# A change to a kernel

A Trainium2 kernel in raw Bass. Each change is traced through the code before it is run; then its result is given, and at the end why.

## The inputs

From the reference program:

~~~python
D_MODEL = 1024
BATCH = 1
SEQ = 256
DEPTH = 1
DEC_BATCH = 8
DEC_SEQ = 4
PAST_LEN = 2048
PAGE_SIZE = 128
N_META = 16
RW_WIDTH = D_MODEL // 2
RW_HEAD_DIM = 64
RW_HEADS = RW_WIDTH // RW_HEAD_DIM
RW_DECAY_LORA = 64
RW_AAA_LORA = 64
RW_GATE_LORA = 128
RW_GN_EPS = RW_HEAD_DIM * 1e-5
GDN_WIDTH = D_MODEL // 2
GDN_HEAD_DIM = 128
GDN_HEADS = GDN_WIDTH // GDN_HEAD_DIM
GDN_CONV = 4
GDN_CHUNK = 64
GDN_CONV_CH = 3 * GDN_WIDTH
N_GROUPS = 4
EXPERTS_PER_GROUP = 8
N_EXPERTS = N_GROUPS * EXPERTS_PER_GROUP
EXPERT_FF = 512
TOP_K_IN_GROUP = 2
RMS_EPS = 1e-6
RW_SIZES = (RW_WIDTH, RW_WIDTH, RW_WIDTH, RW_DECAY_LORA, RW_AAA_LORA, RW_GATE_LORA)
RW_COLS = sum(RW_SIZES)
GDN_COLS = 4 * GDN_WIDTH + 2 * GDN_HEADS
IN_COLS = RW_COLS + GDN_COLS + 2 * D_MODEL
kernel_name = 'hybrid_rwkv7_gdn_hmoe_step'
~~~

The reference program's inputs, by name, type and shape:

~~~text
x_prompt: float32 [1, 256, 1024]
x_sample: float32 [8, 4, 1024]
state_shift: float32 [1, 8, 1024]
state_wkv: float32 [1, 8, 8, 64, 64]
state_conv: float32 [1, 8, 3, 1536]
state_gdn: float32 [1, 8, 4, 128, 128]
meta_tokens: float32 [16, 1024]
norm1_w: float32 [1, 1024]
w_in: float32 [1, 1024, 5896]
mu_shift: float32 [1, 1792]
rw_w0: float32 [1, 512]
rw_w2: float32 [1, 64, 512]
rw_a0: float32 [1, 512]
rw_a2: float32 [1, 64, 512]
rw_g2: float32 [1, 128, 512]
rw_k_k: float32 [1, 512]
rw_k_a: float32 [1, 512]
rw_r_k: float32 [1, 8, 64]
rw_lnx_w: float32 [1, 512]
rw_lnx_b: float32 [1, 512]
gdn_conv_w: float32 [1, 4, 1536]
gdn_A_log: float32 [1, 4]
gdn_dt_bias: float32 [1, 4]
gdn_norm_w: float32 [1, 128]
w_oA: float32 [1, 512, 1024]
w_oB: float32 [1, 512, 1024]
w_o: float32 [1, 1024, 1024]
norm2_w: float32 [1, 1024]
router_g: float32 [1, 1024, 4]
router_g_b: float32 [1, 4]
router_e: float32 [1, 1024, 32]
router_e_b: float32 [1, 32]
moe_w_gate: float32 [1, 32, 1024, 512]
moe_w_up: float32 [1, 32, 1024, 512]
moe_w_down: float32 [1, 32, 512, 1024]
norm_f_w: float32 [1024]
~~~

## The kernel

This version passes the check below. Parts that the changes do not touch are left out, as marked.

~~~python
from contextlib import ExitStack
import numpy as np
import concourse.bass as bass
from concourse import mybir
F32 = mybir.dt.float32
I32 = mybir.dt.int32
ACT = mybir.ActivationFunctionType
ALU = mybir.AluOpType
AX = mybir.AxisListType
P = 128
D = 1024
KD = D // P
NSEQ, TSEQ, META, SEQ = 8, 4, 16, 256
C = 64
COL_META, COL_S, COL_P = 16, 32, 64
N = COL_P + SEQ
NC = N // C
M = N - COL_S
RW_T, QKV_T, Z_T = 14, 12, 4
IN_T = RW_T + QKV_T + Z_T
HR, HG = 8, 4
T4 = 4
# ... lines 23 to 28 stand in the diff
CONVN = XC - 3
class Cols:
    def __init__(self):
        self.at, self.width = {}, 0
    def add(self, name, n):
# ... lines 34 to 36 left out
for _name, _n in (("ident", P), ("ones", P), ("blockones", P), ("center", P), ("sum_r", T4 * 8),
                  ("spread_r", T4 * P), ("sum_g", 8 * 8), ("spread_g", 8 * P), ("gmask0", P),
                  ("gmask1", P), ("incl", N), ("strict", N), ("low", LEVELS * C), ("up", LEVELS * C),
# ... lines 40 to 42 left out
PAR = Cols()
# ... lines 44 to 48 left out
def constants():
# ... lines 50 to 63 left out
    spread = np.broadcast_to((h[:, None, None] == h[None, :, None]), (8, 8, P))
    put("spread_g", spread)
    put("spread_g", spread, 32)
    seq = np.full(C, -1)
# ... lines 68 to 81 left out
    put("seq", np.tile(seq[:, None] == np.arange(NSEQ + 1)[None], (2, 1)))
# ... lines 83 to 94 left out
def build(nc, dram):
    ctx = ExitStack()
    with ctx:
# ... lines 98 to 103 left out
        def K(name):
            return cst[:, CST.at[name][0]:CST.at[name][1]]
        def W(name):
            return par[:, PAR.at[name][0]:PAR.at[name][1]]
        def spread(ap, n):
            return ap.unsqueeze(len(ap.shape)).to_broadcast([*ap.shape, n])
# ... lines 110 to 130 left out
            def take(self, *shape):
                v = at(self.pos, *shape)
                self.pos += int(np.prod(shape))
                return v
# ... lines 135 to 139 left out
        xc = [r.take(XC) for _ in range(2)]
        conv_acc = [r.take(CONVN) for _ in range(2)]
# ... lines 142 to 149 left out
        AR = r.take(T4, NC, 2, C)
# ... lines 151 to 153 left out
        SV = r.take(NC, HR * C)
        BKt = r.take(NC, T4, P)
        PTs = r.take(T4, NC + NSEQ)
# ... lines 157 to 164 left out
        SVm = [r.take(HR * C) for _ in range(2)]
        STr = r.take(T4, P)
# ... lines 167 to 172 left out
        SW = at(proj_at, NSEQ, T4, P)
        assert NSEQ * T4 * P <= RW_T * N
        r = Region(work_at)
        KQ = r.take(HG, NC, 2, C)
        qdec = r.take(HG, N)
        eGb = r.take(HG, N)
# ... lines 179 to 181 left out
        QKD = r.take(NC, HG, C)
        sqg = at(r.pos, 8, N)
        kdec = r.take(NC, HG, P)
        bV = r.take(NC, HG, P)
# ... lines 186 to 192 stand in the diff
        rows = r.take(N)
        srow = r.take(N)
        cols = r.take(NC, P)
# ... lines 196 to 199 left out
        wg_ring = [r.take(2, KD, P) for _ in range(2)]
        wo_ring = [r.take(2, T4, P) for _ in range(2)]
        wf_ring = [r.take(KD, P) for _ in range(2)]
# ... lines 203 to 244 left out
        bank = [ctx.enter_context(nc.psum_tensor(f"bank{i}", [P, 512], F32)) for i in range(8)]
        def bk(i, *shape):
            v = bank[i][:, 0:int(np.prod(shape))]
            if len(shape) > 1:
                names = "abcde"[:len(shape)]
                v = v.rearrange(f"p ({' '.join(names)}) -> p {' '.join(names)}", **dict(zip(names, shape)))
            return v
        S = {n: sem(n) for n in (
            "rms_sq", "rms_mm", "rms_root", "head_sq", "head_sum", "head_root", "head_inv", "head_spread",
            "ld_cst", "ld_par", "ld_x", "xn", "x_packed",
            "ld_w0", "ld_w1", "proj_done", "psum_free", "ab_done",
            "shift_step", "zc_done", "lora_in", "lora_mm", "lora_out", "cum", "exps",
            "bonus_in", "bonus_mm", "bk_done", "gram_r",
# ... lines 258 to 286 left out
        before = {}
# ... lines 288 to 307 left out
            def step(ins):
                count[0] += 1
                ins.then_inc(S[name], 1)
                eng.wait_ge(S[name], count[0])
            return step
        halves = [(0, slice(0, C)), (1, slice(C, P))]
        n_stores = 7
        @block.sync
        def _(sp):
# ... lines 317 to 350 left out
            def load_out(i, k):
                one = dram["w_gab"][bass.ds(i, 1)] if not isinstance(i, int) else dram["w_gab"][i:i + 1]
                two = dram["w_oab"][bass.ds(i, 1)] if not isinstance(i, int) else dram["w_oab"][i:i + 1]
# ... lines 354 to 356 left out
            def load_pair(i, part):
                for k in range(2):
                    if part < 2:
                        src = dram["w_gu"][bass.ds(2 * i + k, 1), :, part].rearrange("a p k c -> p (a k) c")
                        dst = wgu[k][:, part]
                    else:
                        src = dram["w_dn"][bass.ds(2 * i + k, 1)].rearrange("a p k c -> p (a k) c")
# ... lines 364 to 384 left out
            def load_by_experts():
                for ld, _ in parts:
                    sp.wait_ge(S[ld], 32)
                for k in range(2):
                    sp.sem_inc(S[f"ld_e{k}"], 16)
                    sp.sem_inc(S[f"ld_d{k}"], 16)
# ... lines 391 to 408 left out
        def _(pe):
# ... lines 410 to 434 left out
            for part in range(3):
                for t in range(T4):
                    if part:
                        pe.wait_ge(S["lora_out"], T4 * (part - 1) + t + 1)
                    lo = slice(t * P, t * P + P)
                    if part == 0:
                        ins = mm(bk(4 + t, N), W("w2a2")[0:C, lo], xw, start=True, stop=True)
                    elif part == 1:
                        ins = mm(bk(4 + t, N), W("w2a2")[C:P, lo], proj[C:P, 12, :], start=True, stop=True)
                    else:
                        ins = mm(bk(4 + t, N), W("g2")[:, lo], sgx, start=True, stop=True)
                    ins.then_inc(S["lora_mm"], 1)
# ... lines 447 to 462 left out
            pe.wait_ge(S["z_dead"], 1)
# ... lines 464 to 475 left out
            for c in range(NC):
                if c >= 2:
                    pe.wait_ge(S["v_sb"], c - 1)
                for t in range(T4):
                    lo = (8 + t) * N + C * c - C
                    last = pe.transpose(bank[c % 2][:, t * P:t * P + P], flat[:, lo:lo + P], K("ident"))
# ... lines 482 to 484 left out
            for c in range(NC):
                if c >= 2:
                    pe.wait_ge(S["bt_sb"], c - 1)
# ... lines 488 to 496 stand in the diff
                            for t in range(n):
# ... lines 498 to 503 stand in the diff
                            pe.wait_ge(S[f"inv_t1s{slot}"], n_levels - n_jobs + level)
                            for t in range(n):
                                if level < levels - 1:
                                    mm(bank[3 * slot + 1][:, t * P:t * P + P], X_T[:, t, :], T1[:, t, :], start=True, stop=True)
                                last = mm(bank[3 * slot + 2][:, t * P:t * P + P], T1[:, t, :], X_T[:, t, :], start=True, stop=True)
                            last.then_inc(S[f"inv_t2{slot}"], 1)
                pe.wait_ge(S["inv_out"], len(jobs_r) + (len(jobs_g) if name == "g" else 0))
# ... lines 511 to 525 stand in the diff
                for t in range(T4):
                    lhs, rhs = (C0r[:, t, 0, :], K("ident")) if c == 0 else (AR[:, t, c, 0, :], STr[:, t, :])
                    mm(bank[0][0:C, t * P:t * P + P], lhs, rhs, start=True, stop=False)
                    for h in (2 * t, 2 * t + 1):
# ... lines 530 to 549 stand in the diff
                    last.then_inc(S["ch_st"], 1)
                if c:
                    pe.wait_ge(S["ch_y_sb"], c)
                for t in range(T4):
                    lhs, rhs = (K("ident"), C0r[:, t, 1, :]) if c == 0 else (STr[:, t, :], AR[:, t, c, 1, :])
                    mm(bank[3][:, t * C:t * C + C], lhs, rhs, start=True, stop=False)
                    for p_, rows_ in halves:
                        h = 2 * t + p_
                        last = mm(bank[3][rows_, t * C:t * C + C], SV[:, c, h * C:h * C + C], GM[:, c, h, C:P],
                                  start=False, stop=True)
                last.then_inc(S["ch_y"], 1)
            pe.wait_ge(S["ch_y_sb"], NC)
            for t in range(T4):
                mm(bk(4 + t, M), K("center"), ty[:, t, COL_S:], start=True, stop=True).then_inc(S["gn_d"], 1)
            pe.wait_ge(S["head_sq"], 2)
            for t in range(T4):
                last = mm(bank[3][0:8, 0:M], sum_r[:, t, :], gn_sqv[:, t, :], start=(t == 0), stop=(t == T4 - 1))
            last.then_inc(S["head_sum"], 1)
            pe.wait_ge(S["head_inv"], 2)
# ... lines 569 to 595 left out
            for c in range(NC):
                for w_ in range(2):
# ... lines 598 to 600 left out
                    for h in range(HG):
                        src = KQ[:, h, c, 0, :] if w_ == 0 else proj[:, 22 + h, c * C:c * C + C]
                        last = pe.transpose(bank[n % 2][0:C, h * P:h * P + P], src, K("ident"))
                    last.then_inc(S["kv_tr"], 1)
            pe.wait_ge(S["d_done"], 1)
            for c in range(NC):
                if c >= 2:
                    pe.wait_ge(S["ga_done"], c - 1)
                for h in range(HG):
                    last = mm(bank[2 + c % 2][0:C, h * P:h * P + P], KQ[:, h, c, 0, :],
                              KQ[:, h, c].rearrange("p a b -> p (a b)"), start=True, stop=True)
                last.then_inc(S["gram_g"], 1)
# ... lines 613 to 625 stand in the diff
                    pe.wait_ge(S["ch_st_sb"], NC + c)
                for h in range(HG):
# ... lines 628 to 657 stand in the diff
                last = mm(bank[0][0:8, 0:M], sum_g[:, h, :], sqg_o[:, h, :], start=(h == 0), stop=(h == HG - 1))
            last.then_inc(S["head_sum"], 1)
            pe.wait_ge(S["head_inv"], 4)
            for h in range(HG):
                mm(bk(4 + h, M), spread_g[0:8, h, :], srow[0:8, 0:M], start=True, stop=True).then_inc(S["head_spread"], 1)
            pe.wait_ge(S["yB"], 1)
            with pe.Fori(0, KD // 2) as i:
                for s in range(2):
                    pe.wait_ge(S[f"ld_wg{s}"], 32 * i + 32)
                    pe.wait_ge(S["op_free"], 2 * i + s + 1)
                    for g in range(2):
                        for k in range(KD):
                            mm(bk(4 * s + g, M), wg_ring[s][:, g, k, :], xnT[:, k, COL_S:], start=(k == 0), stop=(k == KD - 1))
# ... lines 671 to 809 left out
        def _(act):
# ... lines 811 to 816 left out
            act.sem_inc(S["psum_free"], 2)
            act.sem_inc(S["op_free"], 2)
            act.sem_inc(S["silu_done"], 2)
            def evict(first, end):
                with act.Fori(first, end) as i:
                    for s in range(2):
                        act.wait_ge(S["proj_done"], 2 * i + s + 1)
                        A(proj[:, bass.ds(2 * i + s, 1), :], bk(s, 1, N), ACT.Copy).then_inc(S["psum_free"], 1)
            evict(0, SEG[0])
            act.wait_ge(S["ab_done"], 2)
            A(ab_raw[0:4, :], bank[2][0:4, 0:N], ACT.Copy).then_inc(S["ab_sb"], 1)
            A(ab_raw[32:36, :], bank[3][32:36, 0:N], ACT.Copy).then_inc(S["ab_sb"], 1)
# ... lines 829 to 832 left out
            for part, (dst, bias) in enumerate(((tL, "w0"), (ta, "a0"), (tg, None))):
                for t in range(T4):
                    act.wait_ge(S["lora_mm"], T4 * part + t + 1)
                    if bias:
                        ins = A(dst[:, t, :], bk(4 + t, N), ACT.Sigmoid, bias=W(bias)[:, t:t + 1])
                    else:
                        ins = A(dst[:, t, :], bk(4 + t, N)[:, COL_S:], ACT.Copy)
                    ins.then_inc(S["lora_out"], 1)
# ... lines 841 to 849 left out
            for c in range(NC):
                act.wait_ge(S["v_tr"], c + 1)
                A(SV[C:P, c, :], bank[c % 2][C:P, :], ACT.Copy).then_inc(S["v_sb"], 1)
            for c in range(NC):
                act.wait_ge(S["bt_tr"], c + 1)
                A(BKt[:, c].rearrange("p a b -> p (a b)"), bank[c % 2][:, :], ACT.Copy).then_inc(S["bt_sb"], 1)
            def silu_conv(n):
                act.wait_ge(S["conv_done"], n + 1)
                cv, dst = conv_acc[n % 2], proj[:, RW_T + n, :]
                A(dst[:, COL_S:COL_P].rearrange("p (b t) -> p b t", t=TSEQ),
                  cv[:, 0:7 * NSEQ].rearrange("p (b t) -> p b t", t=7)[:, :, 0:TSEQ], ACT.Silu)
                A(dst[:, COL_META:COL_S], cv[:, 56:56 + META], ACT.Silu)
                A(dst[:, COL_P:], cv[:, 56 + META:], ACT.Silu).then_inc(S["silu_done"], 1)
            def invert(name):
                n_conv = 0
                for two in rounds(name):
                    for slot, _, _, (src, _, n, _, A_T, _, _, _) in two:
# ... lines 867 to 886 stand in the diff
            invert("r")
            act.wait_ge(S["s0_mm"], 1)
            c0 = bk(6, T4, 2, C)
            for x in range(2):
                step(A(C0r[:, :, x, COL_S:], c0[:, :, x, COL_S:], ACT.Copy))
            act.wait_ge(S["sv_zero"], 3)
            act.sem_inc(S["s0_sb"], 1)
            for c in range(NC):
                act.wait_ge(S["ch_rhs"], c + 1)
                A(Rs[0:C, :], bank[0][0:C, :], ACT.Copy).then_inc(S["ch_rhs_sb"], 1)
                act.wait_ge(S["ch_sa"], c + 1)
                A(SV[0:C, c, :], bank[1][0:C, :], ACT.Copy).then_inc(S["ch_sa_sb"], 1)
                act.wait_ge(S["ch_y"], c + 1)
                A(ty[:, :, c * C:c * C + C], bk(3, T4, C), ACT.Copy).then_inc(S["ch_y_sb"], 1)
            for t in range(T4):
                act.wait_ge(S["gn_in"], t + 1)
                ins = A(gn_sqv[:, t, :], ty[:, t, COL_S:], ACT.Square)
            ins.then_inc(S["head_sq"], 1)
            act.wait_ge(S["head_sum"], 2)
            A(small_r[0:8, 0:M], bank[3][0:8, 0:M], ACT.Sqrt, bias=K("gn_eps")[0:8], scale=1.0 / C).then_inc(S["head_root"], 1)
            A(proj[:, RW_T + QKV_T:, :], proj[:, RW_T + QKV_T:, :], ACT.Silu).then_inc(S["z_done"], 1)
            act.wait_ge(S["rwkv_over"], 1)
            act.wait_ge(S["ab_rows"], 1)
            act.wait_ge(S["silu_done"], QKV_T + 2)
# ... lines 911 to 919 left out
            for h in range(HG):
                act.wait_ge(S["g_bc"], 3 * h + 3)
                A(eGb[:, h, :], bk(6, N), ACT.Copy).then_inc(S["g_bc_act"], 1)
# ... lines 923 to 933 left out
            act.wait_ge(S["s0_mm"], 2)
            c0 = bk(6, HG, 2, C)
            step(A(C0g[:, :, 0, COL_S:], c0[:, :, 0, COL_S:], ACT.Copy))
            act.sem_inc(S["s0_k"], 1)
            act.wait_ge(S["sv_zero"], 5)
# ... lines 939 to 945 stand in the diff
            A(sqg_o, oT[:, :, COL_S:], ACT.Square).then_inc(S["head_sq"], 1)
            act.wait_ge(S["head_sum"], 4)
            A(srow[0:8, 0:M], bank[0][0:8, 0:M], ACT.Sqrt, bias=K("eps")[0:8], scale=1.0 / P).then_inc(S["head_root"], 1)
# ... lines 949 to 964 left out
            def dense():
                act.wait_ge(S["gt_tr"], 1)
                A(gateT[0:E, :], bank[7][0:E, 0:3 * P], ACT.Copy).then_inc(S["gateT"], 1)
# ... lines 968 to 974 left out
            def sparse():
                for n in range(6):
                    act.wait_ge(S["xt_tr"], n + 1)
                    A(xtok[:, n // 2, n % 2 * 512:n % 2 * 512 + 512], bank[n % 4][:, :], ACT.Copy).then_inc(S["xtok"], 1)
                def take(i):
                    act.wait_ge(S["sp_gather"], i + 1)
                    for half in range(2):
                        ins = A(xe[:, 4 * half:4 * half + 4, :].rearrange("p k c -> p (k c)"), bank[2 + half][:, :], ACT.Copy)
                    ins.then_inc(S["xe"], 1)
                def pair(i):
# ... lines 985 to 988 left out
                    A(hidT.rearrange("p k c -> p (k c)"), bank[0][:, :], ACT.Copy).then_inc(S["hidT"], 1)
                    act.wait_ge(S["sp_selT"], i + 1)
                    A(selT[:, :], bk(1, 3 * P), ACT.Copy).then_inc(S["selT"], 1)
                    act.wait_ge(S["sp_dn"], i + 1)
                    for half in range(2):
                        ins = A(ye[:, half * 512:half * 512 + 512], bank[4 + half][:, :], ACT.Copy)
                    ins.then_inc(S["sp_ye"], 1)
# ... lines 996 to 1010 left out
        def _(pool):
# ... lines 1012 to 1016 left out
            with pool.Fori(0, QKV_T // 2) as i:
                for s in range(2):
                    n = 2 * i + s
                    pool.wait_ge(S["xc_used"], n + 1)
                    seqs = xc[s][:, 0:7 * NSEQ].rearrange("p (b t) -> p b t", t=7)
                    src = proj[:, bass.ds(n + RW_T, 1), :]
# ... lines 1023 to 1031 left out
                    for d_, s_ in cps:
                        ins = nc.gpsimd.tensor_copy(d_, s_)
                        ins.then_inc(S["xc_step"], 1)
                    pool.wait_ge(S["xc_step"], 12 * i + 6 * s + 6)
                    pool.sem_inc(S["xc_ready"], 1)
        @block.vector
        def _(dve):
            V = nc.vector
            step = own(dve, "dve_own")
            TT, TS, STT, CP = V.tensor_tensor, V.tensor_scalar, V.scalar_tensor_tensor, V.tensor_copy
            step(V.memset(xc[0][:, 56:59], 0.0))
            step(V.memset(xc[1][:, 56:59], 0.0))
            dve.sem_inc(S["xc_init"], 2)
            dve.sem_inc(S["xc_used"], 2)
            dve.sem_inc(S["gu_free"], 2)
            dve.sem_inc(S["acc"], 2)
# ... lines 1048 to 1055 left out
            CP(xnT[:, :, 0:NSEQ], xT[:, :, 0:NSEQ]).then_inc(S["xn"], 1)
# ... lines 1057 to 1059 left out
            dve.sem_inc(S["x_packed"], 1)
            step(V.memset(row_tmp[:, 0:1], 0.0))
            with dve.Fori(0, RW_T) as i:
# ... lines 1063 to 1066 left out
                TT(row_tmp[:, COL_S:COL_P:TSEQ], z[:, 0:NSEQ], z[:, COL_S:COL_P:TSEQ], ALU.subtract).then_inc(S["shift_step"], 1)
# ... lines 1068 to 1070 left out
                STT(z, row_tmp[:, :], W("mu")[:, bass.ds(i, 1)], z, ALU.mult, ALU.add).then_inc(S["shift_step"], 1)
                dve.wait_ge(S["shift_step"], 4 * i + 4)
            dve.sem_inc(S["zc_done"], 1)
# ... lines 1074 to 1105 left out
            TT(t2[:, :, :], t2[:, :, :], spread(W("r_k"), N), ALU.mult).then_inc(S["bonus_in"], 1)
# ... lines 1107 to 1110 left out
            dve.sem_inc(S["z_dead"], 1)
# ... lines 1112 to 1117 left out
            for x in range(2):
# ... lines 1119 to 1121 left out
                v = BK[:, :, 0, x, COL_META:COL_S]
                last = TT(v, v, PTs[:, :, 0:1].to_broadcast([P, T4, META]), ALU.mult)
            step(last)
            dve.sem_inc(S["bar_done"], 1)
            V.memset(SV[0:C], 0.0).then_inc(S["sv_zero"], 1)
            dve.wait_ge(S["v_sb"], NC)
            for p_, rows_ in halves:
                last = V.memset(SW[rows_, :, :, (1 - p_) * C:(2 - p_) * C], 0.0)
            step(last)
            dve.sem_inc(S["z_dead"], 1)
# ... lines 1132 to 1153 stand in the diff
                n_conv, n_out = 0, 0 if name == "r" else len(jobs_r)
                for two in rounds(name):
                    if n_out:
                        dve.wait_ge(S["inv_out"], n_out)
                    n_out += len(two)
                    for slot, n_jobs, n_levels, (_, _, n, _, A_T, X, _, X_T) in two:
                        dve.wait_ge(S[f"inv_at{slot}"], n_jobs + 1)
# ... lines 1161 to 1167 stand in the diff
                            m_low, m_up = over(low[:, level, :], 2 * n), over(up[:, level, :], 2 * n)
                            if level == 0:
                                dve.wait_ge(S[f"inv_t1{slot}"], n_levels + 1)
                                V.copy_predicated(halved(X, n), m_low, bk(3 * slot, HR, C)[:, 0:2 * n, :])\
                                    .then_inc(S[f"inv_upd{slot}"], 1)
                                continue
                            dve.wait_ge(S[f"inv_t2{slot}"], n_levels - n_jobs + level)
                            if level < levels - 1:
# ... lines 1176 to 1183 stand in the diff
                step(V.memset(a, 0.0))
# ... lines 1185 to 1214 stand in the diff
                    v = STr[rows_, :, p_ * C:p_ * C + C]
                    last = TT(v, v, spread(PTs[rows_, :, c], C), ALU.mult)
                step(last)
                for p_, rows_ in halves:
                    v = STr[rows_, :, p_ * C:p_ * C + C]
                    last = TT(v, v, bk(2, T4, P)[rows_, :, p_ * C:p_ * C + C], ALU.add)
                last.then_inc(S["ch_st_sb"], 1)
            for t in range(T4):
                dve.wait_ge(S["gn_d"], t + 1)
                CP(ty[:, t, COL_S:], bk(4 + t, M)).then_inc(S["gn_in"], 1)
# ... lines 1225 to 1237 left out
            dve.sem_inc(S["ab_rows"], 1)
# ... lines 1239 to 1242 left out
            V.tensor_tensor_scan(rows[0:4, :], K("carry")[0:4], srow[0:4, :], 0.0, ALU.mult, ALU.add).then_inc(S["g_cum"], 1)
# ... lines 1244 to 1254 left out
            dve.sem_inc(S["g_kd"], 1)
            for h in range(HG):
                dve.wait_ge(S["g_bc"], 3 * h + 2)
                CP(Dincl[0:C, h, :], bank[4][0:C, 0:N]).then_inc(S["g_bc_dve"], 1)
# ... lines 1259 to 1265 left out
            TS(Dincl[0:C], Dincl[0:C], 0.0, None, ALU.min).then_inc(S["d_arg"], 1)
            STT(cols[0:C, :, 96:100], cols[0:C, :, 32:36], -1.0, ecols[0:C, :, 0:4], ALU.mult, ALU.mult).then_inc(S["ecol2"], 1)
# ... lines 1268 to 1272 left out
            dve.wait_ge(S["silu_done"], QKV_T + 2)
            for t in range(8):
                dve.wait_ge(S["head_spread"], 2 * T4 + t + 1)
                src = proj[:, RW_T + t, :].rearrange("p (c s) -> p c s", s=C)
                ps = bk(1 + t % 2, NC, C)
                if t < 4:
                    ins = STT(KQ[:, t, :, 1, :], src, float(P ** -0.5), ps, ALU.mult, ALU.mult)
                else:
                    ins = TT(KQ[:, t - 4, :, 0, :], src, ps, ALU.mult)
                ins.then_inc(S["kq_done"], 1)
# ... lines 1283 to 1288 left out
            for c in range(NC):
                for w_ in range(2):
                    n = 2 * c + w_
                    dve.wait_ge(S["kv_tr"], n + 1)
                    col = ecols[0:C, c, 4:8] if w_ == 0 else cols[0:C, c, 32:36]
                    TT((kdec, bV)[w_][0:C, c], bk(n % 2, HG, P)[0:C], spread(col, P), ALU.mult).then_inc(S["kv_sb"], 1)
            for c in range(NC):
# ... lines 1296 to 1298 left out
                TT(QKD[0:C, c], ps[:, :, 1, :], Dincl[0:C, :, c * C:c * C + C], ALU.mult).then_inc(S["ga_done"], 1)
            V.memset(C0g[:, :, :, 0:COL_S], 0.0).then_inc(S["sv_zero"], 1)
            dve.wait_ge(S["ga_done"], NC)
# ... lines 1302 to 1327 stand in the diff
                step(TT(Sg, Sg, eGb[:, :, lo:lo + 1].to_broadcast([P, HG, P]), ALU.mult))
                TT(Sg, Sg, bk(2, HG, P), ALU.add).then_inc(S["ch_st_sb"], 1)
            dve.wait_ge(S["head_root"], 4)
            V.reciprocal(srow[0:8, 0:M], srow[0:8, 0:M]).then_inc(S["head_inv"], 1)
            dve.wait_ge(S["z_done"], 1)
            for h in range(HG):
                dve.wait_ge(S["head_spread"], 2 * T4 + 8 + h + 1)
                o = oT[:, h, COL_S:]
                step(STT(o, o, W("gdn_norm"), bk(4 + h, M), ALU.mult, ALU.mult))
            TT(yB[:, :, :], oT[:, :, COL_S:], proj[:, RW_T + QKV_T:, COL_S:], ALU.mult).then_inc(S["yB"], 1)
            with dve.Fori(0, KD // 2) as i:
                for s in range(2):
# ... lines 1340 to 1344 left out
                    TT(merged[:, bass.ds(n, 1), :], sgA[s].unsqueeze(1), sgB[s].unsqueeze(1), ALU.add).then_inc(S["op_merge"], 1)
                    dve.wait_ge(S["op_merge"], n + 1)
                    dve.sem_inc(S["op_free"], 1)
            with dve.Fori(0, KD // 2) as i:
                for s in range(2):
                    n = 2 * i + s
                    dve.wait_ge(S["fin_mm"], n + 1)
                    TT(hT[:, bass.ds(n, 1), :], xT[:, bass.ds(n, 1), COL_S:], bk(s, 1, M), ALU.add).then_inc(S["h_done"], 1)
                    dve.wait_ge(S["h_done"], n + 1)
                    dve.sem_inc(S["op_free"], 1)
# ... lines 1355 to 1384 left out
            dve.sem_inc(S["rt_sum"], 1)
# ... lines 1386 to 1407 left out
            TS(flag, flag_f, CAP + 0.5, None, ALU.is_gt).then_inc(S["flag"], 1)
            CP(acc, hT).then_inc(S["acc_init"], 1)
            dve.wait_ge(S["acc_init"], 1)
            def dense():
                dve.wait_ge(S["gateT"], 1)
                for s in range(2):
                    TS(gsel[s][0:E], gateT[0:E, 0:M], K("ident")[0:E, s:s + 1], None, ALU.mult).then_inc(S["gsel"], 1)
                with dve.Fori(0, E // 2) as i:
                    for s in range(2):
                        e = 2 * i + s
                        dve.wait_ge(S["gb_mm"], e + 1)
                        for f in range(4):
# ... lines 1420 to 1424 left out
                            dve.sem_inc(S["gu_free"], 1)
# ... lines 1426 to 1431 left out
            def sparse():
                dve.sem_inc(S["sp_acc"], 2)
                def select(i):
                    for s in range(2):
                        ins = TT(sel[:, :, s, :], over(K("iota"), 3),
                                 slot[:, :, bass.ds(2 * i + s, 1)].to_broadcast([P, 3, CAP]), ALU.is_equal)
                    ins.then_inc(S["sp_sel"], 1)
                def weigh(i):
                    for s in range(2):
                        ins = TT(selG[:, :, s, :], sel[:, :, s, :],
                                 gate[:, :, bass.ds(2 * i + s, 1)].to_broadcast([P, 3, CAP]), ALU.mult)
                    ins.then_inc(S["sp_selg"], 1)
                def add(i):
# ... lines 1445 to 1493 left out
def kernel(**inputs):
# ... lines 1495 to 1503 left out
    def put(name, a, row=0):
        a = a.reshape(a.shape[0], -1)
        lo = PAR.at[name][0]
# ... lines 1507 to 1540 left out
    for name, shape in SHAPES.items():
        arrays[name] = np.ascontiguousarray(arrays[name])
        assert arrays[name].shape == shape, (name, arrays[name].shape, shape)
        dram[name] = nc.dram_tensor(name, shape, F32, kind="ExternalInput").ap()
    for name, shape in OUT_SHAPES.items():
        dram[name] = nc.dram_tensor(name, shape, F32, kind="ExternalOutput").ap()
# ... lines 1547 to 1556 left out
~~~

## The check

Each version is built for the chip and then run in the instruction-level simulator with its race detector on. The run must end, and the outputs must be finite and agree with the reference within bounds. A version can fail by a data race, a semaphore race, a deadlock, NaN or inf, wrong values, a read of memory that it has not written, or a refusal by the build. The simulator fills memory that was never written with NaN and refuses most reads of bytes that still belong to an earlier tile.

## Change 1, to the kernel above

~~~diff
--- before.py
+++ after.py
@@ -23,6 +23,7 @@
 G, EG, E, FF = 4, 8, 32, 512
 LEVELS = 6
 SEG = (RW_T // 2, 9, 11, 13)
+TAPS = 3
 CAP = 64
 E2 = E + 4
 XC = 7 * NSEQ + 3 + META + SEQ
@@ -186,7 +187,7 @@
         XTg = r.take(NC, HG, C)
         invXg, invTg = ([r.take(T4, P) for _ in range(2)] for _ in range(2))
         Rg = r.take(HG, P)
-        VN = r.take(HG * P)
+        VNs = [r.take(HG * P) for _ in range(2)]
         VNm = [r.take(HG * P) for _ in range(2)]
         Sg = r.take(HG, P)
         C0g = r.take(HG, 2, C)
@@ -488,9 +489,22 @@
                 for t in range(T4):
                     last = pe.transpose(bank[c % 2][:, t * P:t * P + P], BK[:, t, c].rearrange("p a b -> p (a b)"), K("ident"))
                 last.then_inc(S["bt_tr"], 1)
+            def start_states(name, b):
+                r, lo = name == "r", COL_S + TSEQ * b
+                c0 = bk(6, T4, 2, C)
+                if b == 0:
+                    pe.wait_ge(S["ld_sw"], 32 if r else 48)
+                    pe.wait_ge(S["z_dead"], 2)
+                for t in range(T4):
+                    src = AR[:, t, 0, :, lo:lo + TSEQ] if r else KQ[:, t, 0, :, lo:lo + TSEQ]
+                    last = mm(c0[:, t, :, lo:lo + TSEQ], SW[:, b, t, :], src, start=True, stop=True)
+                if b == NSEQ - 1:
+                    last.then_inc(S["s0_mm"], 1)
             def invert(name):
+                done = 0
                 for two in rounds(name):
-                    for level in range(LEVELS):
+                    last_round = len(two) == 1
+                    for level in range(max(j[3][3] for j in two)):
                         now = [j for j in two if level < j[3][3]]
                         for slot, n_jobs, n_levels, (_, _, n, levels, A_T, X, T1, X_T) in now:
                             pe.wait_ge(S[f"inv_upd{slot}"], n_levels + n_jobs + level + 1)
@@ -498,6 +512,10 @@
                                 rhs = K("ident") if level == 0 else X[:, t, :]
                                 last = mm(bank[3 * slot][:, t * P:t * P + P], A_T[:, t, :], rhs, start=True, stop=True)
                             last.then_inc(S[f"inv_t1{slot}"], 1)
+                        if last_round:
+                            for b in range(done, min(done + 2, NSEQ)):
+                                start_states(name, b)
+                            done = min(done + 2, NSEQ)
                         if level == 0:
                             continue
                         for slot, n_jobs, n_levels, (_, _, n, levels, A_T, X, T1, X_T) in now:
@@ -511,15 +529,19 @@
             pe.wait_ge(S["gm_done"], 2 * NC)
             pe.wait_ge(S["bt_sb"], NC)
             invert("r")
-            pe.wait_ge(S["ld_sw"], 32)
-            pe.wait_ge(S["z_dead"], 2)
-            c0 = bk(6, T4, 2, C)
-            for b in range(NSEQ):
-                lo = COL_S + TSEQ * b
+            pe.wait_ge(S["s0_sb"], 1)
+            def sample_state(name, n):
+                k = n + (0 if name == "r" else NSEQ + 1)
+                pe.wait_ge(S["svm"], k + 1)
+                if n >= 3:
+                    pe.wait_ge(S["sm_sb"], n - 2 + (0 if name == "r" else NSEQ))
                 for t in range(T4):
-                    last = mm(c0[:, t, :, lo:lo + TSEQ], SW[:, b, t, :], AR[:, t, 0, :, lo:lo + TSEQ], start=True, stop=True)
-            last.then_inc(S["s0_mm"], 1)
-            pe.wait_ge(S["s0_sb"], 1)
+                    lo = slice(t * P, t * P + P)
+                    if name == "r":
+                        last = mm(bank[4 + n % 2][:, lo], BKt[:, 0, t, :], SVm[n % 2][:, lo], start=True, stop=True)
+                    else:
+                        last = mm(bank[4 + n % 2][:, lo], kdec[0:C, 0, t, :], VNm[n % 2][0:C, lo], start=True, stop=True)
+                last.then_inc(S["sm_mm"], 1)
             for c in range(NC):
                 if c:
                     pe.wait_ge(S["ch_st_sb"], c)
@@ -530,20 +552,17 @@
                         last = mm(bank[0][0:C, h * C:h * C + C], GM[:, c, h, 0:C], SV[:, c, h * C:h * C + C],
                                   start=False, stop=(h % 2 == 1))
                 last.then_inc(S["ch_rhs"], 1)
+                if c:
+                    sample_state("r", 2 * c - 1)
                 pe.wait_ge(S["ch_rhs_sb"], c + 1)
                 for h in range(HR):
                     last = mm(bank[1][0:C, h * C:h * C + C], XTr[0:C, c, h, :], Rs[0:C, h * C:h * C + C], start=True, stop=True)
                 last.then_inc(S["ch_sa"], 1)
+                if c:
+                    sample_state("r", 2 * c)
                 pe.wait_ge(S["ch_sa_sb"], c + 1)
                 if c == 0:
-                    for b in range(NSEQ + 1):
-                        pe.wait_ge(S["svm"], b + 1)
-                        if b >= 2:
-                            pe.wait_ge(S["sm_sb"], b - 1)
-                        for t in range(T4):
-                            last = mm(bank[4 + b % 2][:, t * P:t * P + P], BKt[:, 0, t, :], SVm[b % 2][:, t * P:t * P + P],
-                                      start=True, stop=True)
-                        last.then_inc(S["sm_mm"], 1)
+                    sample_state("r", 0)
                 else:
                     for t in range(T4):
                         last = mm(bank[2][:, t * P:t * P + P], BKt[:, c, t, :], SV[:, c, t * P:t * P + P], start=True, stop=True)
@@ -613,13 +632,6 @@
             pe.wait_ge(S["ga_done"], NC)
             pe.wait_ge(S["kv_sb"], 2 * NC)
             invert("g")
-            pe.wait_ge(S["ld_sw"], 48)
-            c0 = bk(6, HG, 2, C)
-            for b in range(NSEQ):
-                lo = COL_S + TSEQ * b
-                for h in range(HG):
-                    last = mm(c0[:, h, :, lo:lo + TSEQ], SW[:, b, h, :], KQ[:, h, 0, :, lo:lo + TSEQ], start=True, stop=True)
-            last.then_inc(S["s0_mm"], 1)
             pe.wait_ge(S["s0_sb"], 2)
             for c in range(NC):
                 if c:
@@ -628,30 +640,27 @@
                     lhs, rhs = (C0g[:, h, 0, :], K("ident")) if c == 0 else (KQ[:, h, c, 0, :], Sg[:, h, :])
                     last = mm(bank[0][0:C, h * P:h * P + P], lhs, rhs, start=True, stop=True)
                 last.then_inc(S["ch_rhs"], 1)
+                if c:
+                    sample_state("g", 2 * c - 1)
                 pe.wait_ge(S["ch_rhs_sb"], NC + c + 1)
                 for h in range(HG):
                     last = mm(bank[1][0:C, h * P:h * P + P], XTg[0:C, c, h, :], Rg[0:C, h, :], start=True, stop=True)
                 last.then_inc(S["ch_sa"], 1)
+                if c:
+                    sample_state("g", 2 * c)
                 pe.wait_ge(S["ch_sa_sb"], NC + c + 1)
                 if c == 0:
-                    for b in range(NSEQ + 1):
-                        pe.wait_ge(S["svm"], NSEQ + 1 + b + 1)
-                        if b >= 2:
-                            pe.wait_ge(S["sm_sb"], NSEQ + b - 1)
-                        for h in range(HG):
-                            last = mm(bank[4 + b % 2][:, h * P:h * P + P], kdec[0:C, 0, h, :], VNm[b % 2][0:C, h * P:h * P + P],
-                                      start=True, stop=True)
-                        last.then_inc(S["sm_mm"], 1)
+                    sample_state("g", 0)
                 else:
                     for h in range(HG):
-                        last = mm(bank[2][:, h * P:h * P + P], kdec[0:C, c, h, :], VN[0:C, h * P:h * P + P], start=True, stop=True)
+                        last = mm(bank[2][:, h * P:h * P + P], kdec[0:C, c, h, :], VNs[c > 0][0:C, h * P:h * P + P], start=True, stop=True)
                     last.then_inc(S["ch_st"], 1)
                 if c:
                     pe.wait_ge(S["ch_y_sb"], NC + c)
                 for h in range(HG):
                     lhs, rhs = (K("ident"), C0g[:, h, 1, :]) if c == 0 else (Sg[:, h, :], qdec[:, h, c * C:c * C + C])
                     mm(bank[3][:, h * C:h * C + C], lhs, rhs, start=True, stop=False)
-                    last = mm(bank[3][:, h * C:h * C + C], VN[0:C, h * P:h * P + P], QKD[0:C, c, h, :], start=False, stop=True)
+                    last = mm(bank[3][:, h * C:h * C + C], VNs[c > 0][0:C, h * P:h * P + P], QKD[0:C, c, h, :], start=False, stop=True)
                 last.then_inc(S["ch_y"], 1)
             pe.wait_ge(S["head_sq"], 4)
             for h in range(HG):
@@ -867,20 +876,26 @@
                         for odd in range(2):
                             ins = A(blocks(A_T, odd, n), heads(src, odd), ACT.Copy)
                         ins.then_inc(S[f"inv_at{slot}"], 1)
-                    for level in range(LEVELS):
-                        if name == "r" and 0 < n_conv <= QKV_T:
-                            silu_conv(n_conv - 1)
-                        n_conv += 1
+                    for level in range(max(j[3][3] for j in two)):
                         for slot, n_jobs, n_levels, (_, _, n, levels, _, _, T1, _) in two:
                             if 0 < level < levels:
                                 act.wait_ge(S[f"inv_t1{slot}"], n_levels + level + 1)
                                 A(T1[:, 0:n].rearrange("p a b -> p (a b)"), bank[3 * slot][:, 0:n * P], ACT.Copy)\
                                     .then_inc(S[f"inv_t1s{slot}"], 1)
+                        if name == "r":
+                            for tile in range(QKV_T):
+                                if (4 * tile + 3) // TAPS == n_conv - 1:
+                                    silu_conv(tile)
+                        n_conv += 1
                     for slot, n_jobs, n_levels, (_, dst, n, levels, _, _, _, X_T) in two:
                         act.wait_ge(S[f"inv_upd{slot}"], n_levels + n_jobs + levels + 1)
                         for odd in range(2):
                             ins = A(heads(dst, odd), blocks(X_T, odd, n), ACT.Copy)
                         ins.then_inc(S["inv_out"], 1)
+                if name == "r":
+                    for tile in range(QKV_T):
+                        if (4 * tile + 3) // TAPS >= n_conv - 1:
+                            silu_conv(tile)
             act.wait_ge(S["gm_done"], 2 * NC)
             act.wait_ge(S["at_zero"], 1)
             nc.scalar.preload_act_table(ACT.Silu)
@@ -939,7 +954,7 @@
             act.sem_inc(S["s0_sb"], 1)
             for c in range(NC):
                 act.wait_ge(S["ch_sa"], NC + c + 1)
-                A(VN[0:C, :], bank[1][0:C, :], ACT.Copy).then_inc(S["ch_sa_sb"], 1)
+                A(VNs[c > 0][0:C, :], bank[1][0:C, :], ACT.Copy).then_inc(S["ch_sa_sb"], 1)
                 act.wait_ge(S["ch_y"], NC + c + 1)
                 A(oT[:, :, c * C:c * C + C], bk(3, HG, C), ACT.Copy).then_inc(S["ch_y_sb"], 1)
             act.wait_ge(S["ch_y_sb"], 2 * NC)
@@ -1132,22 +1147,20 @@
             V.memset(C0r[:, :, :, 0:COL_S], 0.0).then_inc(S["sv_zero"], 1)
             V.memset(STr, 0.0).then_inc(S["sv_zero"], 1)
             cw = W("conv").rearrange("p (q j) -> p q j", q=QKV_T)
-            def convolve(n):
-                dve.wait_ge(S["xc_ready"], n + 1)
-                dve.wait_ge(S["silu_done"], n + 1)
-                for j in range(4):
-                    w_ = cw[:, n, j:j + 1]
-                    x = xc[n % 2][:, j:j + CONVN]
-                    if j == 0:
-                        ins = TS(conv_acc[n % 2], x, w_, None, ALU.mult)
-                    else:
-                        ins = STT(conv_acc[n % 2], x, w_, conv_acc[n % 2], ALU.mult, ALU.add)
-                    if j < 3:
-                        ins.then_inc(S["conv_step"], 1)
-                        dve.wait_ge(S["conv_step"], 3 * n + j + 1)
-                ins.then_inc(S["conv_done"], 1)
-                dve.wait_ge(S["conv_done"], n + 1)
-                dve.sem_inc(S["xc_used"], 1)
+            def convolve(n, j):
+                w_, x, acc_ = cw[:, n, j:j + 1], xc[n % 2][:, j:j + CONVN], conv_acc[n % 2]
+                if j == 0:
+                    dve.wait_ge(S["xc_ready"], n + 1)
+                    dve.wait_ge(S["silu_done"], n + 1)
+                    TS(acc_, x, w_, None, ALU.mult).then_inc(S["conv_step"], 1)
+                elif j < 3:
+                    dve.wait_ge(S["conv_step"], 3 * n + j)
+                    STT(acc_, x, w_, acc_, ALU.mult, ALU.add).then_inc(S["conv_step"], 1)
+                else:
+                    dve.wait_ge(S["conv_step"], 3 * n + 3)
+                    STT(acc_, x, w_, acc_, ALU.mult, ALU.add).then_inc(S["conv_done"], 1)
+                    dve.wait_ge(S["conv_done"], n + 1)
+                    dve.sem_inc(S["xc_used"], 1)
             low = K("low").rearrange("p (l c) -> p l c", l=LEVELS).bitcast(I32)
             up = K("up").rearrange("p (l c) -> p l c", l=LEVELS).bitcast(I32)
             def invert(name):
@@ -1161,7 +1174,7 @@
                         CP(X[:, 0:n, :], over(K("ident"), n))
                         step(CP(X_T[:, 0:n, :], over(K("ident"), n)))
                         V.copy_predicated(halved(X_T, n), over(up[:, 0, :], 2 * n), halved(A_T, n)).then_inc(S[f"inv_upd{slot}"], 1)
-                    for level in range(LEVELS):
+                    for level in range(max(j[3][3] for j in two)):
                         for slot, n_jobs, n_levels, (_, _, n, levels, _, X, _, X_T) in two:
                             if level >= levels:
                                 continue
@@ -1176,8 +1189,9 @@
                                 V.copy_predicated(halved(X, n), m_low, bk(3 * slot + 1, HR, C)[:, 0:2 * n, :])
                             V.copy_predicated(halved(X_T, n), m_up, bk(3 * slot + 2, HR, C)[:, 0:2 * n, :])\
                                 .then_inc(S[f"inv_upd{slot}"], 1)
-                        if name == "r" and n_conv < QKV_T:
-                            convolve(n_conv)
+                        if name == "r":
+                            for tap in range(TAPS * n_conv, min(TAPS * n_conv + TAPS, 4 * QKV_T)):
+                                convolve(tap // 4, tap % 4)
                         n_conv += 1
             dve.wait_ge(S["psum_free"], IN_T + 2)
             for a in invA:
@@ -1185,30 +1199,37 @@
             dve.sem_inc(S["at_zero"], 1)
             dve.wait_ge(S["gm_done"], 2 * NC)
             invert("r")
-            for c in range(NC):
-                if c == 0:
-                    dve.wait_ge(S["ch_sa_sb"], 1)
-                    dve.wait_ge(S["ld_sw"], 32)
-                    dve.wait_ge(S["s0_mm"], 1)
-                    for b in range(NSEQ + 1):
-                        if b >= 2:
-                            dve.wait_ge(S["sm_mm"], b - 1)
-                        TS(SVm[b % 2], SV[:, 0, :], K("seq")[:, b:b + 1], None, ALU.mult).then_inc(S["svm"], 1)
-                        if b < NSEQ:
-                            for p_, rows_ in halves:
-                                v = SW[rows_, b, :, p_ * C:p_ * C + C]
-                                last = TT(v, v, spread(PTs[rows_, :, NC + b], C), ALU.mult)
-                            step(last)
-                        dve.wait_ge(S["sm_mm"], b + 1)
-                        for p_, rows_ in halves:
-                            src = bk(4 + b % 2, T4, P)[rows_, :, p_ * C:p_ * C + C]
-                            if b < NSEQ:
-                                v = SW[rows_, b, :, p_ * C:p_ * C + C]
-                                last = TT(v, v, src, ALU.add)
-                            else:
-                                last = CP(STr[rows_, :, p_ * C:p_ * C + C], src)
-                        last.then_inc(S["sm_sb" if b < NSEQ else "ch_st_sb"], 1)
-                    continue
+            def mask_r(n):
+                b = NSEQ if n == 0 else n - 1
+                if n >= 2:
+                    dve.wait_ge(S["sm_mm"], n - 1)
+                TS(SVm[n % 2], SV[:, 0, :], K("seq")[:, b:b + 1], None, ALU.mult).then_inc(S["svm"], 1)
+            def sample_r(n):
+                b = n - 1
+                for p_, rows_ in halves:
+                    v = SW[rows_, b, :, p_ * C:p_ * C + C]
+                    last = TT(v, v, spread(PTs[rows_, :, NC + b], C), ALU.mult)
+                step(last)
+                dve.wait_ge(S["sm_mm"], n + 1)
+                for p_, rows_ in halves:
+                    v = SW[rows_, b, :, p_ * C:p_ * C + C]
+                    last = TT(v, v, bk(4 + n % 2, T4, P)[rows_, :, p_ * C:p_ * C + C], ALU.add)
+                last.then_inc(S["sm_sb"], 1)
+            dve.wait_ge(S["ch_sa_sb"], 1)
+            mask_r(0)
+            mask_r(1)
+            dve.wait_ge(S["sm_mm"], 1)
+            for p_, rows_ in halves:
+                last = CP(STr[rows_, :, p_ * C:p_ * C + C], bk(4, T4, P)[rows_, :, p_ * C:p_ * C + C])
+            last.then_inc(S["ch_st_sb"], 1)
+            mask_r(2)
+            dve.wait_ge(S["ld_sw"], 32)
+            dve.wait_ge(S["s0_mm"], 1)
+            for c in range(1, NC):
+                for n in (2 * c - 1, 2 * c):
+                    sample_r(n)
+                    if n + 2 <= NSEQ:
+                        mask_r(n + 2)
                 dve.wait_ge(S["ch_st"], c)
                 dve.wait_ge(S["ch_y"], c + 1)
                 for p_, rows_ in halves:
@@ -1302,26 +1323,34 @@
             invert("g")
             dve.wait_ge(S["s0_k"], 1)
             TT(C0g[:, :, 1, COL_S:], bk(6, HG, 2, C)[:, :, 1, COL_S:], eGb[:, :, COL_S:COL_P], ALU.mult).then_inc(S["sv_zero"], 1)
+            def mask_g(n):
+                b = NSEQ if n == 0 else n - 1
+                if n >= 2:
+                    dve.wait_ge(S["sm_mm"], NSEQ + 1 + n - 1)
+                TS(VNm[n % 2][0:C], VNs[0][0:C, :], K("seq")[0:C, b:b + 1], None, ALU.mult).then_inc(S["svm"], 1)
+            def sample_g(n):
+                b, lo = n - 1, COL_S + TSEQ * n - 1
+                step(TT(SW[:, b], SW[:, b], eGb[:, :, lo:lo + 1].to_broadcast([P, HG, P]), ALU.mult))
+                dve.wait_ge(S["sm_mm"], NSEQ + 1 + n + 1)
+                TT(SW[:, b], SW[:, b], bk(4 + n % 2, HG, P), ALU.add).then_inc(S["sm_sb"], 1)
             for c in range(NC):
                 dve.wait_ge(S["ch_rhs"], NC + c + 1)
                 step(TT(Rg[0:C], bk(0, HG, P)[0:C], spread(cols[0:C, c, 96:100], P), ALU.mult))
                 TT(Rg[0:C], Rg[0:C], bV[0:C, c], ALU.add).then_inc(S["ch_rhs_sb"], 1)
                 if c == 0:
                     dve.wait_ge(S["ch_sa_sb"], NC + 1)
+                    mask_g(0)
+                    mask_g(1)
+                    dve.wait_ge(S["sm_mm"], NSEQ + 2)
+                    CP(Sg, bk(4, HG, P)).then_inc(S["ch_st_sb"], 1)
+                    mask_g(2)
                     dve.wait_ge(S["ld_sw"], 48)
-                    for b in range(NSEQ + 1):
-                        if b >= 2:
-                            dve.wait_ge(S["sm_mm"], NSEQ + 1 + b - 1)
-                        TS(VNm[b % 2][0:C], VN[0:C, :], K("seq")[0:C, b:b + 1], None, ALU.mult).then_inc(S["svm"], 1)
-                        if b < NSEQ:
-                            lo = COL_S + TSEQ * b + TSEQ - 1
-                            step(TT(SW[:, b], SW[:, b], eGb[:, :, lo:lo + 1].to_broadcast([P, HG, P]), ALU.mult))
-                        dve.wait_ge(S["sm_mm"], NSEQ + 1 + b + 1)
-                        if b < NSEQ:
-                            TT(SW[:, b], SW[:, b], bk(4 + b % 2, HG, P), ALU.add).then_inc(S["sm_sb"], 1)
-                        else:
-                            CP(Sg, bk(4 + b % 2, HG, P)).then_inc(S["ch_st_sb"], 1)
+                    dve.wait_ge(S["s0_mm"], 2)
                     continue
+                for n in (2 * c - 1, 2 * c):
+                    sample_g(n)
+                    if n + 2 <= NSEQ:
+                        mask_g(n + 2)
                 dve.wait_ge(S["ch_st"], NC - 1 + c)
                 dve.wait_ge(S["ch_y"], NC + c + 1)
                 lo = c * C + C - 1
~~~

### Trace

1. Hunks in order.
 - TAPS = 3 is added.
 - VN becomes VNs, two buffers of HG*P = 512 floats, so 2 KiB more per partition.
 - PE gets start_states (SW against AR or KQ, bank 6, s0_mm), issued two sequences per level in the round with one job.
 - Level loops end at the largest level count of the round.
 - sample_state replaces the c == 0 block of nine matmul groups (banks 4 and 5, svm, sm_sb, sm_mm), two per later chunk, for "r" and "g".
 - The g chain picks VNs[c > 0].
 - ACT: silu_conv follows a tap schedule, and VNs is written.
 - DVE: convolve works per tap, and mask_r, sample_r, mask_g and sample_g spread the state updates over chunks 1 to 4.

2. Constants: N = 64 + 256 = 320, NC = 5, QKV_T = 12, so 48 taps. The job table is left out. At three taps a level, 16 levels are needed. Five r jobs in rounds of 2, 2, 1 with levels 6, 6 and at least 4 give 16 or more. Start states need four levels at two each for s0_mm to be incremented. A 16-long meta sequence in chunk 0 would give 4. The table is not printed, so this rests on it, but the numbers meet exactly.

3. Do the conv semaphores still count? Tile n tap 0 raises conv_step to 3n+1. Tap 1 waits 3n+1 and raises it to 3n+2; tap 2 waits 3n+2 and raises it to 3n+3; tap 3 waits 3n+3. For n = 11 the last wait is 36 = 3*12. Every accumulator read has its wait, which matters because the Trainium skill (VectorE page) says the DRAIN does not make a same-engine read-after-write safe.

4. Can ACT and DVE block each other over silu? Tap 0 of tile n is in level slot 4n//3 and waits silu_done n+1, thus silu of tile n-2. ACT issues that one in slot (4(n-2)+3)//3 + 1 = (4n-2)//3, never later than 4n//3. ACT's T1 copy before it in the same slot needs only updates DVE issued before its taps. ACT's wait conv_done names a tile finished one slot earlier. Tile 11 ends at tap 47, slot 15. With n_conv = 16 the tail test 15 >= 15 emits it, while tile 10 (slot 14) was emitted at n_conv 15. No tile is missed or doubled, so no cycle appears here.

5. Start states: bank 6 is outside the inversion banks 3*slot to 3*slot+2. SW is awaited by ld_sw 32 or 48, and z_dead 2 is awaited. For g, the former reader of bank 6 is ACT's eGb copy. PE first waits inv_upd of that job, which DVE gives after inv_at, which ACT gives after that copy. The SP lines that load SW are left out. DVE changes SW only after s0_mm 1 or 2.

6. r samples, first trips. DVE: ch_sa_sb 1, mask_r(0) (svm 1), mask_r(1) (svm 2), sm_mm 1, bank 4 copied to STr, ch_st_sb 1, then mask_r(2) waiting sm_mm 1. PE at c = 0 issues n = 0 into bank 4. At c = 1 it waits ch_st_sb 1, then n = 1 into bank 5 and n = 2 into bank 4, which is free by that ch_st_sb. Middle, n = 3: PE waits sm_sb 1, so bank 5 of n = 1 has been read. mask_r(3) waits sm_mm 2, so SVm[1] of n = 1 has been consumed. These hold.

7. Could PE and DVE block each other at a later chunk? At c = 2 PE waits ch_st_sb 2. DVE gives it after sample_r(1), sample_r(2), ch_st 1 and ch_y 2, all issued by PE in c = 1. mask_r(3) and mask_r(4) come before that. n = 4 needs sm_sb 2, already given. No cycle.

8. Last trip, c = 4. PE waits ch_st_sb 4 and issues n = 7 into bank 5 after `pe.wait_ge(S["sm_sb"], n - 2 + ...)` = 5. It issues n = 8 into bank 4 after sm_sb 6. It then issues ch_st, ch_y and `pe.wait_ge(S["ch_y_sb"], NC)`. Directly after comes `mm(bk(4 + t, M), K("center"), ty[:, t, COL_S:], ...)`, writing bank 4 for t = 0 and bank 5 for t = 1. What makes PE know that DVE has read banks 4 and 5?

9. DVE reads them in sample_r(7) and sample_r(8): `TT(v, v, bk(4 + n % 2, T4, P)[...], ALU.add)`, giving sm_sb 7 and 8. PE's largest sm_sb wait in r is 6. ch_st_sb 5 comes from DVE at the end of c = 4, and in the printed lines PE waits no r value above 4. ch_y_sb, ch_rhs_sb and ch_sa_sb come from ACT, whose r loop waits ch_rhs, ch_sa and ch_y only, all PE increments. So no path runs from DVE's last two reads to PE's group-norm writes. In the old code all nine samples lay before ch_st_sb 1, which PE waited at c = 1; the move takes that order away.

10. Does DVE's ch_y 5 wait help? It holds DVE after sample_r(8), not PE. DVE's work on n = 8 is multiplies, a wait and adds, while PE and ACT need sa, ch_st, y and two copies. An overlap is possible, and by order alone nothing forbids it. The Trainium skill (PSUM page) says TensorE writing while VectorE reads one bank and quadrant is a collision, without arbitration.

11. g samples: `lo = COL_S + TSEQ * n - 1` with b = n-1 equals the old index. svm k = n + 9, sm_sb n - 2 + 8 and sm_mm 9 + n + 1 agree. After the g chain PE writes bank 0, and bk(4 + h) only after head_inv 4, which DVE gives after sample_g(8). This end is ordered, unlike r's.

12. VNs: ACT writes VNs[0] at c = 0 and VNs[1] afterwards, each before ch_sa_sb. For c = 2 the overwrite follows ch_sa, issued after PE's c = 1 reads, and matmuls complete in order. mask_g up to n = 8 reads VNs[0], which stays intact. The 2 KiB of growth cannot be totalled from the printed lines.

13. Weighing: the counts agree and no deadlock shows, subject to the hidden job table and SP program. The fault met is the unordered pair on banks 4 and 5 at the end of the r chain, DVE's samples 8 and 7 against the centring matmuls. It lacks an ordering edge on every schedule, so the race detector is expected to report it.

Verdict before the run: it fails with a data race (chance of passing: 7 in 100).

### Result

The version failed with a data race.

~~~text
PsumBankConflict: PSUM bank conflict (core 0): PE WRITE(bank4) and the earlier DVE READ(bank4) both use PSUM bank 4, partitions 0-31, and nothing orders them: the earlier instruction is DVE instruction #286 and engine PE is only synchronized with DVE instructions through #279.
Prior Instruction I-3834 : DVE TensorTensor wait:S[sm_mm]>=9 out=[dt.float32@sb_arena_set+8192:[[41100, 64], [128, 4], [1, 64]]] in=[dt.float32@sb_arena_set+8192:[[41100, 64], [128, 4], [1, 64]], dt.float32@bank4_set:[[512, 64], [128, 4], [1, 64]]] op=AluOpType.add 
Current Instruction I-1235 :  PE Matmult wait:S[ch_y_sb]>=5 out=[dt.float32@bank4_set:[[512, 128], [1, 288]]] in=[dt.float32@sb_arena_set+27474:[[41100, 128], [1, 288]], dt.float32@sb_cst_set+384:[[4347, 128], [1, 128]]] start_tensor_calc=True stop_tensor_calc=True tile_size=(128, 128) tile_position=(0, 0)  update:S[gn_d]++1
~~~

## Trying a fix

Step 9 found it. The PE WRITE(bank4) after S[ch_y_sb]>=5 is the t = 0 centring matmul; DVE #286, waiting sm_mm>=9, is the n = 8 add, beyond PE's known #279. PE needs sm_sb at NSEQ, which also covers bank 5's n = 7.

~~~diff
--- before.py
+++ after.py
@@ -579,4 +579,5 @@
                 last.then_inc(S["ch_y"], 1)
             pe.wait_ge(S["ch_y_sb"], NC)
+            pe.wait_ge(S["sm_sb"], NSEQ)
             for t in range(T4):
                 mm(bk(4 + t, M), K("center"), ty[:, t, COL_S:], start=True, stop=True).then_inc(S["gn_d"], 1)
~~~

sample_r(8) gives the eighth sm_sb after both of its bank 4 reads, and sample_r(7) precedes it on DVE. PE has already issued sm_mm 9, so the wait can be met. The ninth sm_sb comes only in the g chain, after later PE work, so the count is safe. The risk is a second fault in the g half, whose job table and SP loads are left out; its printed waits look complete. Chance of passing: 84 in 100.

The patched version passed the check.

The pass confirms that the r end now has its missing edge; the patched version was not run on a chip. The patch cures the fault and keeps the spread samples. It gives up only the overlap of DVE's last samples with PE's centring matmuls: banks 4 and 5 do not allow it for t = 0 and t = 1, and t = 2 and t = 3, on banks 6 and 7, are issued behind those. No other printed place needs mending: `head_inv` 4 orders the g end. The forecast's worry over left-out g lines did not come true.

## Why change 1 failed

The Trainium skill (PSUM page) gives the deciding rule: two engines on one bank and quadrant must be ordered. Before the change, all nine samples preceded `ch_st_sb` 1, which PE awaited at c = 1, and that protected the same centring lines.

The page says that the hardware does not arbitrate, so a chip could raise a collision or add wrong data to SW whenever the timing overlaps. Not run on a chip.

The trace in hindsight. The forecast before the run was right, and by the real cause. Steps 8 and 9 decided it. The message names the bank 4 pair; the bank 5 pair rests on the code.

Step 5 is false in "DVE changes SW only after s0_mm 1 or 2": DVE also clears SW with `V.memset(SW[rows_, ...], 0.0)` before `z_dead` reaches 2. PE's `z_dead` wait orders that clear.

Step 2's job count and levels rested on left-out lines, as did the SP part of step 5. The patched version keeps these schedules, so its pass settles that doubt for the check. It also settles the space left open in step 12. The failing run did not get as far as testing the g end in step 11. The patched version adds no wait there, so its pass bears out that the `head_inv` wait suffices.

To carry over. When reads of a PSUM bank are moved from before an awaited increment to the last trips of a loop, check the next writer of that bank after the loop: its waits must cover the final reads, not only those two samples back.
